# A change to a kernel

A Trainium2 kernel in raw Bass. Each change is traced through the code before it is run; then its result is given, and at the end why.

## The inputs

From the reference program:

~~~python
D_MODEL = 1024
BATCH = 1
SEQ = 256
DEPTH = 2
CHUNK = 64
PLE_DIM = 256
N_A = DEPTH // 2
N_B = DEPTH - N_A
POOL_WINDOWS = (2, 4, 8, 16)
N_POOL_GROUPS = len(POOL_WINDOWS)
POOL_GROUP_DIM = D_MODEL // N_POOL_GROUPS
POOL_WMAX = max(POOL_WINDOWS)
SB_HEADS = 16
SB_HEAD_DIM = D_MODEL // SB_HEADS
SB_SCALE = SB_HEAD_DIM ** -0.5
Q_BLOCK = 128
EPS = 1e-6
MLA_HEADS = 8
MLA_NOPE = 64
MLA_ROPE = 32
MLA_V = 64
MLA_QK = MLA_NOPE + MLA_ROPE
MLA_Q_RANK = 256
MLA_KV_RANK = 128
ROPE_THETA = 10000.0
MOBA_HEADS = 8
MOBA_HEAD_DIM = 64
MOBA_W = MOBA_HEADS * MOBA_HEAD_DIM
MOBA_BLOCK = 256
MOBA_TOPK = 3
MOBA_Q_CHUNK = 16
S5_GROUP = 16
S5_GROUPS = D_MODEL // S5_GROUP
S5_STATE = 64
S5_CHUNK = 128
DT_MIN = 1e-3
DT_MAX = 1e-1
D_FF = 4 * D_MODEL
N_EVEN = (DEPTH + 1) // 2
N_ODD = DEPTH // 2
IN_SIZES = [MLA_Q_RANK, MLA_KV_RANK, MLA_ROPE, MOBA_W, MOBA_W, MOBA_W]
IN_COLS = sum(IN_SIZES)
IN_SPLITS = [int(v) for v in np.cumsum(IN_SIZES)[:-1]]
def setup_inputs(seed=0):
    out = dict(first_inputs(seed))
    for name, value in second_inputs(seed + 1).items():
        if name != "x":
            out[name + "_2"] = value
    return out
def setup_inputs(seed=0):
    import zlib
    import numpy as np
    out = dict(_drawn_inputs(seed))
    spreads = {}
    factors = {'a_norm': 2.715,
     'a_scale': 3.822,
     'kv_norm': 5.144,
     'k_norm': 8.0,
     'b_norm': 5.034,
     'b_q_norm': 8.0,
     'mix_norm_g_2': 6.69,
     'g_cq_2': 8.0,
     'g_ckv_2': 8.0,
     'g_qn_mla_2': 8.0,
     'g_kn_mla_2': 8.0,
     'g_qn_moba_2': 8.0,
     'g_kn_moba_2': 8.0,
     'lam_re_2': 64.0,
     'lam_im_2': 34.816,
     'log_dt_2': 39.88,
     'b_re_2': 46.808,
     'b_im_2': 50.288,
     'c_re_2': 48.664,
     'c_im_2': 51.8,
     'ffn_norm_g_2': 8.0}
    for name, (base, spread) in spreads.items():
        noise = np.random.default_rng([zlib.crc32(name.encode()), seed]).standard_normal(out[name].shape)
        drawn = base * np.exp(spread * noise) if base else spread * noise
        out[name] = __import__('jax').numpy.asarray(drawn.astype(out[name].dtype))
    for name, factor in factors.items():
        out[name] = (out[name] * factor).astype(out[name].dtype)
    return out
~~~

## The kernel

This version passes the check below. Parts that the changes do not touch are left out, as marked.

~~~python
from contextlib import ExitStack
import concourse.bass as bass
from concourse import mybir
F32 = mybir.dt.float32
BF16 = mybir.dt.bfloat16
F32R = mybir.dt.float32r
ALU = mybir.AluOpType
ACT = mybir.ActivationFunctionType
AX_X = mybir.AxisListType.X
P = 128
S, D = 256, 1024
NT = S // P
# ... lines 13 to 15 left out
RING = 2
PARTS = 3
BLK = 4096
NH = 16
HD = 64
MH, MQK, MNOPE, MROPE = 8, 96, 64, 32
G, GI, GP = 64, 16, 64
GH, GQ = 2, 32
L = 8
NC = S // L
FB = 8
FC = 8
NB = FC * 2 * 4 * GI
QS = (0, 2, 1, 3)
FS = tuple(2 * QS[m % 4] + m // 4 for m in range(FC))
UG_BLOCKS = (0, 2, 1, 3)
AHEAD = 3
MOBA_TURNS = {4: ("qmoba", 0), 5: ("qmoba", 1), 6: ("kmoba", 0), 7: ("kmoba", 1)}
BIG = -1.0e30
LAG = 2
# ... lines 36 to 43 stand in the diff
            "d_skip": 8, "g_cq": 2, "g_ckv": 1, "k_norm": 1, "q_norm": 1, "qn_mla": 1, "kn_mla": 1,
            "qn_moba": 1, "kn_moba": 1}
VEC_AT = {}
for _n, _k in VEC_ROWS.items():
    VEC_AT[_n] = sum(VEC_ROWS[m] for m in VEC_AT)
NVEC = sum(VEC_ROWS.values())
CONST_COLS = {"ident": 128, "tneg": 128, "skip_at": 128, "mask_st": 128, "mask_ts": 128, "cos": 32, "sin": 32,
              "same_j": 128, "in_chunk": 16, "ramp": 32}
CONST_AT = {}
for _n, _k in CONST_COLS.items():
    CONST_AT[_n] = sum(CONST_COLS[m] for m in CONST_AT)
NCONST = sum(CONST_COLS.values())
NPOOL = 4 * 384
def constants():
# ... lines 58 to 70 left out
    half = MROPE // 2
# ... lines 72 to 77 left out
    for g, w in enumerate(WINDOWS):
# ... lines 79 to 83 left out
class Units:
    def __init__(self):
        self.at, self.bank, self.before, self.by, self.count = {}, [], [], [], []
        self.last, self.turn, self.banks, self.high = {}, 0, list(range(8)), {}
    def add(self, name, freed_by, bank=None):
        if freed_by == "av":
            self.high[name] = len(self.high) + 1
            freed_by = "v"
        if bank is None:
            bank = self.banks[self.turn % len(self.banks)]
            self.turn += 1
        q = len(self.bank)
        assert name not in self.at, name
        self.at[name] = q
        self.bank.append(bank)
        self.before.append(self.last.get(bank))
        self.by.append(freed_by)
        self.count.append(self.by.count(freed_by))
        self.last[bank] = q
    def done(self, name):
        return self.at[name] + 1
    def emptied(self, name):
        return self.count[self.at[name]]
    def freed_in_order(self, names):
        counts = sorted(self.count[self.at[name]] for name in names)
        for name, count in zip(names, counts):
# ... lines 110 to 128 left out
def plan():
# ... lines 130 to 182 left out
    for b in range(5):
        if b < 4:
            u.add(("ug", b), "v", bank=4 + b)
        if b >= 2:
            u.add(("inject", b - 2), "v", bank=2 + b)
    u.add(("inject", 3), "v", bank=7)
    for part in range(2):
        for n in (2 * part, 2 * part + 1):
            u.add(("toep", n), "", bank=n)
        for n in (2 * part, 2 * part + 1):
            u.add(("state_out", n), "v" if n == 2 else "a", bank=n)
# ... lines 194 to 196 left out
    for h in range(2):
        gemm(u, ("val", h), 1, "v")
# ... lines 199 to 201 left out
    u.freed_in_order([("T", ("ffn", 1), 0), ("T", ("ffn", 1), 1), (("val", 1), 0, 0), (("val", 1), 0, 1)])
    mlp_plan(u, 1)
    return u
def soft_plan(u):
# ... lines 206 to 210 left out
    for i in range(2 * MH + AHEAD + 1):
        if i < MH:
            u.add(("scores", i), "a", bank=i % 4)
        elif i < 2 * MH and i % 2 == 0:
# ... lines 215 to 251 left out
def loads(w):
# ... lines 253 to 256 left out
    def add(name, parts, reader):
        out.append((name, parts, reader))
# ... lines 259 to 268 left out
    two("q", b_in, 0, "q")
    for nb in range(2):
        add(("zb", nb), [(0, cols(b_in, D + 512 * nb, D + 512 * nb + 512))], (("zb", nb), 0, 1))
    two("b_out", b_out, 0, "b_out")
    two("gate1", w["ple_gate_w"][1], 0, "gate1")
    w_in = w["w_in_2"][0]
    add("wc", [(0, cols(w_in, 0, 416))], ("wc", 0, 1))
    add("wq", [(0, cols(w_in, 416, 928))], ("wq", 0, 1))
    add("lowrank", [(0, cols(w["w_uq_2"][0], 0, 768)), (1536, cols(w["w_ukv_2"][0], 0, 1024))], ("ukv", 1, 1))
    add("wk", [(0, cols(w_in, 928, 1440))], ("wk", 0, 1))
    add("wv", [(0, cols(w_in, 1440, 1952))], ("wv", 0, 1))
    two("w_o", w["w_o_2"][0], 0, "w_o")
    mlp_loads(w, add, cols, 0)
    def glu(name, h):
# ... lines 283 to 289 stand in the diff
    return out
def mlp_loads(w, add, cols, layer):
    w1, w2 = w["w_ff1_2"][layer], w["w_ff2_2"][layer]
    for i in range(FB + 1):
        if i < FB:
            add(("f1", layer, i), [(0, cols(w1, 512 * i, 512 * i + 512))], (("f1", layer, i), 0, HID_BANKS[layer] - 1))
        if i:
            add(("f2", layer, i - 1), [(0, w2[512 * (i - 1):512 * (i - 1) + 512, :].rearrange("(k p) n -> p k n", p=P))],
                ("f2", (FB - 1) * layer + i - 1) if i - 1 < FB - 1 else ("acc", layer, 3))
def program(nc, w, out):
    import numpy as np
    u = plan()
    blocks = loads(w)
    slot = {name: n % RING for n, (name, _, _) in enumerate(blocks)}
    done = u.done
    split_names = [name for name, _, _ in blocks if name[0] in SPLIT or name in SPLIT]
    split_names.insert(split_names.index(("f2", 0, FB - 1)) + 1, ("val", 0))
    order = {name: n for n, name in enumerate(split_names)}
    landed, arrived = {}, [[0, 0] for _ in range(RING)]
    for name, parts, _ in blocks:
        counts = arrived[slot[name]]
        for half in range(2 if name in order else 1):
            if name == ("u", 0) and half == 0:
                continue
            counts[half] += 16 if name in order else 16 * len(parts)
            landed[name, half] = counts[half]
    reader_of = {name: reader for name, _, reader in blocks}
    reader_of["val", 0] = (("val", 0), 0, 1)
    size = {name: 8 * 416 if name == "wc" else BLK for name in split_names}
    with ExitStack() as ctx:
        def sb(name, shape, dt=F32):
            return ctx.enter_context(nc.sbuf_tensor(name, shape, dt))
        def sem(name):
            return ctx.enter_context(nc.semaphore(name))
        ps = [ctx.enter_context(nc.psum_tensor(f"bank{i}", [P, 512], F32)) for i in range(8)]
        x = sb("x", [P, NT, D])
        h = sb("h", [P, NT, D])
        sp_hi = nc.alloc_sbuf_tensor_at("sp_hi", [P, 4, 384], F32R, offset=nc.sbuf_base)
        sp_lo = nc.alloc_sbuf_tensor_at("sp_lo", [P, 4, 384], F32R, offset=nc.sbuf_base + 4 * KC * S)
        hT = sb("hT", [P, 2, KC, S], F32R)
        hT_hi, hT_lo = hT[:, 0], hT[:, 1]
        ple_rows = nc.alloc_sbuf_tensor_at("ple_rows", [P, 2, D], F32, offset=nc.sbuf_base)
# ... lines 332 to 336 left out
        ring = sb("ring", [P, RING, BLK])
        split_at = nc.sbuf_base
        whi = sb("whi", [P, PARTS, BLK // 2], F32R)
        wlo = sb("wlo", [P, PARTS, BLK // 2], F32R)
        spare = nc.alloc_sbuf_tensor_at("spare", [P, 2, PARTS, BLK // 2], F32, offset=split_at)
# ... lines 342 to 370 left out
        block_landed = [[sem(f"block_landed{i}{half}") for half in "ab"] for i in range(RING)]
        (pe_done, act_emptied, dve_emptied, tables_landed, p_landed, pools_landed, vecs_landed,
         masks_ready, gains_ready, x_updated, ssq_ready, ms_ready, rstd_ready, headms_ready, headr_ready,
         heads_normed, logs_ready, sp_ready, lowms_ready, lowr_ready, max_ready, f2_done, halves_ready,
         dt_ready, zr_ready, exp_ready, angle_ready, sin_ready, s5_landed, inputs_scaled,
         injects_made, readouts_made, zeros_ready, zeros_stored, x_chunked, rows_ready, skips_scaled, states_ready,
         regrouped, waves_turned, waves_ready, fades_ready, gelu_ready,
         act_step, dve_step, pool_step, out_stored) = (
            sem(n) for n in (
                "pe_done", "act_emptied", "dve_emptied", "tables_landed", "p_landed",
                "pools_landed", "vecs_landed", "masks_ready", "gains_ready", "x_updated",
                "ssq_ready", "ms_ready", "rstd_ready", "headms_ready", "headr_ready",
                "heads_normed", "logs_ready", "sp_ready", "lowms_ready", "lowr_ready", "max_ready",
                "f2_done", "halves_ready", "dt_ready", "zr_ready", "exp_ready", "angle_ready",
                "sin_ready", "s5_landed", "inputs_scaled", "injects_made", "readouts_made", "zeros_ready",
                "zeros_stored", "x_chunked", "rows_ready", "skips_scaled", "states_ready", "regrouped", "waves_turned", "waves_ready", "fades_ready",
                "gelu_ready", "act_step", "dve_step", "pool_step", "out_stored"))
        toep_landed, val_landed = ([sem(f"{n}_landed{b}") for b in range(2)] for n in ("toep", "val"))
        readout_stored, taps_stored = ([sem(f"{n}_stored{b}") for b in range(2)] for n in ("readout", "taps"))
        x_half_landed = [sem(f"x_half_landed{b}") for b in range(2)]
        piece_landed = [sem(f"piece_landed{kk}") for kk in range(4)]
        ident_landed, piece_high, piece_low = (sem(n) for n in ("ident_landed", "piece_high", "piece_low"))
        ple_landed = sem("ple_landed")
        high_made, low_made, high_turned, inv_ready, gelu_high, relu_ready, first_used, exps_ready = (
            sem(n) for n in ("high_made", "low_made", "high_turned", "inv_ready", "gelu_high", "relu_ready",
                             "first_used", "exps_ready"))
        regrouped_by_act, first_gelus = sem("regrouped_by_act"), sem("first_gelus")
        sp_high, sp_low = sem("sp_high"), sem("sp_low")
        hid_made, hid_high, hid_low = sem("hid_made"), sem("hid_high"), sem("hid_low")
        gained = {"k": "kv_norm", "v": "kv_norm", "q": "b_norm", "zb": "b_norm"}
        def half_of(g):
            name = split_names[g // 2]
            n = size[name] // 2
            return name, slice(n * (g % 2), n * (g % 2) + n), (slice(None), g % PARTS, slice(0, n))
        def raw_rows(g):
            name, cols, _ = half_of(g)
            return val_rows[:, g % 2, :] if name == ("val", 0) else ring[:, slot[name], cols]
# ... lines 408 to 411 left out
        def weights(name, k, n, at=0):
            return ring[:, slot[name], at:at + k * n].rearrange("p (k n) -> p k n", k=k)
        def tok(at, n=D):
            return work[:, at:at + NT * n].rearrange("p (t n) -> p t n", t=NT)
        def bank(name):
            return ps[u.bank[u.at[name]]]
# ... lines 418 to 438 left out
        def hid_parts(n):
            return (hidT_hi, hidT_lo) if n < FB - 1 else (hT_hi, hT_lo)
# ... lines 441 to 452 left out
        ug = work[:, 2048:4096].rearrange("p (g c) -> p g c", g=G)
        states = aux[:, 0:2048].rearrange("p (x c) -> p x c", c=NC)
        spun, crossed, driven = (aux[:, 2240 + 1024 * n:3264 + 1024 * n].rearrange("p (r m c) -> p r m c", r=2, m=4)
                                 for n in range(3))
        faded = pT[:, :, :, :].rearrange("p l k s -> p (l k s)").rearrange("p (r m c) -> p r m c", r=2, m=4)
        waves = h
        fades = sig[:, :, :].rearrange("p b (x c) -> p (b x) c", c=NC)
        junk = pT[:, :, :, :].rearrange("p l c s -> p (l c s)")
        toep_slot = [(2 * order["val", 0] + part) % PARTS for part in range(2)]
        val_rows = work[:, 4096:8192].rearrange("p (b n) -> p b n", b=2)
        rmap = aux[:, 2048:2048 + NC]
        rrow = aux[:, 2080:2080 + NC].rearrange("p (t c) -> p t c", t=NT)
        yc = work[:, 0:2048].rearrange("p (f j n) -> p f j n", f=2, j=L)
        ybuf = work[:, 10240:12288].rearrange("p (c s) -> p c s", c=KC)
# ... lines 467 to 472 stand in the diff
                else:
                    sp.wait_ge(first_used, order["f2", 0, FB - 1] + 1)
                sp.wait_ge(zeros_stored, 64)
                for b in range(2):
                    sp.wait_ge(taps_stored[b], 16 * (part + 1))
                for pair in pairs:
# ... lines 479 to 486 stand in the diff
            for kk in range(4):
                sp.dma_start(ring[:, 0, 512 * kk:512 * kk + 512], first[:, kk]).then_inc(piece_landed[kk], 16)
            sp.dma_start(x[:, :, 512:D], w["x"].rearrange("b (t p) n -> p (b t) n", p=P)[:, :, 512:D])\
                .then_inc(x_half_landed[1], 16)
            sp.dma_start(ring[:, 0, BLK // 2:BLK].rearrange("p (k n) -> p k n", k=KC // 2), first[:, KC // 2:KC])\
                .then_inc(block_landed[0][1], 16)
            def ple_in(l):
                sp.dma_start(ple_rows[:, :, :], w["ple_w"][l].rearrange("(k p) n -> p k n", p=P)).then_inc(ple_landed, 16)
            for n, (name, parts, _) in enumerate(blocks):
                if n == 0:
                    continue
                if name == "w_group":
                    ple_in(0)
                if name == ("k", 0):
                    sp.wait_ge(pe_done, done(("ple0", 1, 1)))
                    ple_in(1)
                if n == 2:
                    sp.dma_start(cst[:, P:], w["tables"][:, P:]).then_inc(tables_landed, 16)
                    sp.dma_start(aux[:, 2048:2048 + NPOOL], w["pools"]).then_inc(pools_landed, 16)
                    for l in range(2):
                        sp.dma_start(p_tok[:, l], w["p"][l, 0].rearrange("(t p) n -> p t n", p=P)).then_inc(p_landed, 16)
                if name == ("readout", 1):
                    toep_in(0, (0,))
                    sp.wait_ge(pe_done, done(("wT", FC - 1, 1)))
                    for t in range(NT):
                        for nb in range(2):
                            sp.wait_ge(dve_emptied, u.emptied(("acc", 0, 2 * t + nb)))
                            at = 64 * nb + 16 * t
                            sp.dma_start(xch[at:at + 16, :, :], x[:, t, 512 * nb:512 * nb + 256]).then_inc(x_chunked, 16)
                    sp.wait_ge(x_chunked, 16 * 8)
                    toep_in(0, (1,))
                    toep_in(1)
# ... lines 519 to 524 stand in the diff
                if name in order:
                    (_, src), = parts
                    k, width = src.shape[1] // 2, src.shape[2]
                    for half in range(2):
                        if n >= RING:
                            before, _, reader = blocks[n - RING]
                            if before in order:
                                whole = size[before] != size[name] or half
                                sp.wait_ge(low_made, 2 * order[before] + (2 if whole else 1))
                            else:
                                sp.wait_ge(pe_done, done(reader))
                        dst = ring[:, slot[name], half * k * width:(half + 1) * k * width]
                        sp.dma_start(dst.rearrange("p (k n) -> p k n", k=k), src[:, half * k:(half + 1) * k])\
                            .then_inc(block_landed[slot[name]][half], 16)
                    continue
                if n >= RING:
                    before, _, reader = blocks[n - RING]
                    if before in order:
                        sp.wait_ge(low_made, 2 * order[before] + 2)
                    else:
                        sp.wait_ge(pe_done, done(reader))
# ... lines 546 to 552 stand in the diff
                        dst = dst.rearrange("p (k n) -> p k n", k=src.shape[1])
                    sp.dma_start(dst, src).then_inc(block_landed[slot[name]][0], 16)
            for t in range(NT):
                sp.wait_ge(dve_emptied, u.emptied(("acc", 1, 2 * t + 1)))
                sp.dma_start(out.rearrange("b (t p) n -> p (b t) n", p=P)[:, t], x[:, t, :]).then_inc(out_stored, 16)
            sp.wait_ge(out_stored, 16 * NT)
        @block.tensor
        def _(pe):
            def begin(name):
                before = u.before[u.at[name]]
                if before is not None and u.by[before] == "a":
                    pe.wait_ge(act_emptied, u.count[before])
                elif before is not None:
                    pe.wait_ge(dve_emptied, u.count[before])
                return bank(name)
            def emptied(name):
                if u.by[u.at[name]] == "a":
                    pe.wait_ge(act_emptied, u.emptied(name))
                else:
                    pe.wait_ge(dve_emptied, u.emptied(name))
            def weights_here(name):
                pe.wait_ge(block_landed[slot[name]][0], landed[name, 0])
            def turn(stage, src, units=range(4), width=P, chunks=8, ready=None):
                for k in units:
                    b = begin(("T", stage, k))
                    if ready:
                        ready(k)
                    for cc in range(2):
                        c = 2 * k + cc
                        if c < chunks:
                            for t in range(NT):
                                last = pe.transpose(b[0:width, cc * S + t * P:cc * S + t * P + P],
                                                    src[:, t, c * width:(c + 1) * width], ident)
                    last.then_inc(pe_done, 1)
            def three(bank_cols, parts, at, w_high, w_low, first, last):
                high, low = parts
                pe.matmul(bank_cols, high[:, at[0], at[1]], w_high, start=first, stop=False)
                pe.matmul(bank_cols, high[:, at[0], at[1]], w_low, start=False, stop=False)
                return pe.matmul(bank_cols, low[:, at[0], at[1]], w_high, start=False, stop=last)
            def part_views(g, k, width):
                _, _, at = half_of(g)
                return (v[at].rearrange("p (k n) -> p k n", n=width) for v in (whi, wlo))
            def product(stage, nb, name, width=512, turned_by=None, gelus=False, between=None, first=None, pieces=False,
                        amid=None):
                banks = [begin((stage, nb, t)) for t in range(NT)]
                for half in range(2):
                    g = 2 * order[name] + half
# ... lines 600 to 602 left out
                    for t in range(NT):
                        for kk in range(4):
# ... lines 605 to 611 left out
                            last = three(banks[t][:, 0:width], (hT_hi, hT_lo), (k, slice(t * P, t * P + P)),
# ... lines 613 to 617 left out
                        elif t:
                            last.then_inc(first_used, 1)
                        elif first:
# ... lines 621 to 627 left out
            def early_products(count):
                for _ in range(count):
                    pe.matmul(ps[7][:, 0:P], allneg[:, :], allneg[:, :], start=True, stop=True, skip_group_check=True)
# ... lines 631 to 653 left out
            for g in range(4):
                b = begin(("pool", g))
                emptied(("u", g // 2, 1))
                for cc in range(2):
                    c = 2 * g + cc
                    pe.matmul(b[:, cc * S:cc * S + REACH], u_tok[:, 0, c * P:(c + 1) * P], pools[:, g, 0:REACH],
                              start=(cc == 0), stop=False, skip_group_check=True)
                    last = pe.matmul(b[:, cc * S + P:(cc + 1) * S], u_tok[:, 1, c * P:(c + 1) * P],
                                     pools[:, g, S:S + P], start=False, stop=True, skip_group_check=True)
                last.then_inc(pe_done, 1)
            weights_here("w_group")
            wg = ring[:, slot["w_group"], 0:2048].rearrange("p (g k n) -> p g k n", g=4, k=2)
# ... lines 666 to 707 left out
            def stick_logits(c):
                pair = [begin(("logits", 2 * c + odd)) for odd in range(2)]
# ... lines 710 to 712 left out
                for b, r in zip(pair, rows):
                    pe.matmul(b[:, 0:S], kT[r, c, 0:P], qT[r, c, :], start=True, stop=False, skip_group_check=True)
                for b, r in zip(pair, rows):
                    pe.matmul(b[:, S:S + P], kT[r, c, P:S], qT[r, c, P:S], start=False, stop=False,
                              skip_group_check=True)
                for b in pair:
                    pe.matmul(b[:, 0:P], bf[:, 0, :], bf[:, 1, :], start=False, stop=False, skip_group_check=True)
                    pe.matmul(b[:, S:S + P], bf[:, 0, :], bf[:, 1, :], start=False, stop=False,
                              skip_group_check=True).then_inc(pe_done, 1)
            def stick_logs(n):
                b = bank(("loga", n))
                pe.wait_ge(sp_ready, n + 1)
                pe.matmul(b[:, P:S], allneg[:, :], sps[:, n % 4, S:S + P], start=False, stop=False,
                          skip_group_check=True)
                pe.wait_ge(sp_high, n + 1)
                pe.matmul(b[:, 0:384], tneg_r[:, :], sp_hi[:, n % 4, :], start=False, stop=False, skip_group_check=True)
                pe.wait_ge(sp_low, n + 1)
                pe.matmul(b[:, 0:384], tneg_r[:, :], sp_lo[:, n % 4, :], start=False, stop=True,
                          skip_group_check=True).then_inc(pe_done, 1)
# ... lines 732 to 771 left out
            for nb in range(2):
                weights_here("lowrank")
                wkv = ring[:, slot["lowrank"], 1536 + 512 * nb:2048 + 512 * nb]
# ... lines 775 to 786 left out
            def score_masks(i, b):
                pe.matmul(b[:, 0:P], bf[:, 0, :], bf[:, 2, :], start=False, stop=False, skip_group_check=True)
                pe.matmul(b[:, S:S + P], bf[:, 0, :], bf[:, 2, :], start=False, stop=True,
                          skip_group_check=True).then_inc(pe_done, 1)
            def mla_scores(i):
# ... lines 792 to 795 left out
                pe.matmul(b[:, 0:P], tq[0:MQK, i, 0:P], tk[0:MQK, i, 0:P], start=True, stop=False, skip_group_check=True)
                pe.matmul(b[:, P:P + S], tq[0:MQK, i, P:S], tk[0:MQK, i, :], start=False, stop=False,
                          skip_group_check=True)
                score_masks(i, b)
            def moba_scores(i):
                pair = [begin(("scores", i + odd)) for odd in range(2)]
# ... lines 802 to 806 left out
                for b, r in zip(pair, rows):
                    pe.matmul(b[:, 0:P], tq[r, c, 0:P], tk[r, c, 0:P], start=True, stop=False, skip_group_check=True)
                for b, r in zip(pair, rows):
                    pe.matmul(b[:, P:P + S], tq[r, c, P:S], tk[r, c, :], start=False, stop=False, skip_group_check=True)
                for odd, b in enumerate(pair):
# ... lines 812 to 830 left out
            for i in range(2 * MH + AHEAD + 1):
                if i < MH:
                    mla_scores(i)
                elif i < 2 * MH and i % 2 == 0:
# ... lines 835 to 849 left out
            def hidden(layer, i, ready):
                name = ("f1", layer, i)
                banks = [begin((name, 0, n)) for n in range(HID_BANKS[layer])]
                for half in range(2):
                    g = 2 * order[name] + half
                    w_high, w_low = part_views(g, 4, 512)
                    pe.wait_ge(low_made, g + 1)
                    for c in range(4):
# ... lines 858 to 860 left out
                        for kk in range(4):
# ... lines 862 to 864 left out
                            if HID_BANKS[layer] == 4:
                                pe.matmul(b[:, :], w_high[:, kk, cols], hT[:, :, k, :], start=k == 0, stop=False,
                                          skip_group_check=True)
                            else:
                                pe.matmul(b[:, at:at + S], w_high[:, kk, cols], hT_hi[:, k, :],
                                          start=k == 0 and at == 0, stop=False, skip_group_check=True)
                                pe.matmul(b[:, at:at + S], w_high[:, kk, cols], hT_lo[:, k, :], start=False, stop=False,
                                          skip_group_check=True)
                            last = pe.matmul(b[:, at:at + S], w_low[:, kk, cols], hT_hi[:, k, :], start=False,
                                             stop=k == KC - 1, skip_group_check=True)
                        if half and (HID_BANKS[layer] == 4 or c % 2):
                            last.then_inc(pe_done, 1)
                        elif half == 0 and c == 3:
                            last.then_inc(first_used, 1)
                        elif half == 0 and c == 1 and i == 0:
# ... lines 880 to 882 left out
            def mlp(layer, ready):
                acc = [ps[k] for k in range(4)]
                for i in range(FB + 1):
# ... lines 886 to 888 left out
                    elif layer == 0:
# ... lines 890 to 892 left out
                    if i == FB:
                        halves = [tuple(part_views(2 * order[("f2", layer, n)] + half, 2, D)) for half in range(2)]
                        pe.wait_ge(low_made, 2 * order[("f2", layer, n)] + 1)
                        pe.wait_ge(hid_low, 2 * (FB * layer + n) + 1)
                        for t in range(NT):
                            for nb in range(2):
                                cols = slice(nb * 512, nb * 512 + 512)
                                for k in range(4):
                                    if k == 2 and t == 0 and nb == 0:
                                        pe.wait_ge(low_made, 2 * order[("f2", layer, n)] + 2)
# ... lines 903 to 909 left out
                    elif i:
                        for half in range(2):
                            g = 2 * order[("f2", layer, n)] + half
# ... lines 913 to 946 left out
            def constant_products(name, count):
                idle = begin(name)
                for _ in range(count):
                    pe.matmul(idle[:, :], hT_hi[:, 0, 0:P], hT_hi[:, 0:2, :].rearrange("p c s -> p (c s)"), start=True,
                              stop=True, skip_group_check=True)
            constant_products(("ug", 0), KEEP[0])
# ... lines 953 to 957 left out
            constant_products(("ug", 0), KEEP[1])
# ... lines 959 to 966 left out
            def inject_product(n):
                b = begin(("inject", n))
# ... lines 969 to 984 left out
            def tap_product(n):
                b = begin(("toep", n))
                part, half = n // 2, n % 2
                wt = [spare[:, pair, toep_slot[part], :].rearrange("p (s j m h o) -> p s j m h o", s=4, j=L, m=2, h=GH)
                      for pair in range(2)]
                for s in range(4):
                    for q in range(4):
                        rows = slice(32 * QS[q], 32 * QS[q] + 32)
                        last = pe.matmul(b[rows, s * P:(s + 1) * P].rearrange("p (j o) -> p j o", j=L),
                                         ug[:, GQ * half + 8 * QS[q] + 4 * part + s, :], wt[q // 2][:, s, :, q % 2, half, :],
                                         start=(s == 0), stop=False, skip_group_check=True)
                last.then_inc(pe_done, 1)
            def read_out(part, halves, quarters):
                wr = weights(("readout", part), 32, P)
                for s in range(4):
                    for r in range(2):
                        for half in halves:
                            rows = slice(GP * half, GP * half + GP)
                            for q in quarters:
                                to = slice(32 * QS[q], 32 * QS[q] + 32)
                                last = pe.matmul(bank(("state_out", 2 * part + half))[to, s * P:(s + 1) * P],
                                                 states[rows, 8 * (4 * part + q) + 4 * r + s, :], wr[rows, 8 * q + 4 * r + s, :],
                                                 start=False, stop=(r == 1), skip_group_check=True)
                            if s == 3 and r == 1 and q == 3:
                                last.then_inc(pe_done, 1)
            def state_turn(n):
                b = begin(("state_outT", n))
                half = n // 2
                for part in range(2):
                    emptied(("state_out", 2 * part + half))
                for jj in range(4):
                    last = pe.transpose(b[:, jj * P:(jj + 1) * P], yc[:, half, 4 * (n % 2) + jj, :], ident)
                last.then_inc(pe_done, 1)
            for part in range(2):
                pe.wait_ge(toep_landed[part], 16 * 8)
                for half in range(GH):
                    tap_product(2 * part + half)
                weights_here(("readout", part))
                if part == 0:
                    pe.wait_ge(states_ready, 1)
# ... lines 1025 to 1030 stand in the diff
                    read_out(1, (0, 1), (2, 3))
            for n in range(4):
                state_turn(n)
            for hh in range(2):
                for name in ("val", "gate"):
                    product((name, hh), 0, (name, hh), gelus=(name, hh) == ("val", 0), between=(
                        lambda: turn(("ffn", 1), x, units=(0, 1), ready=x_gated(8))) if (name, hh) == ("gate", 1) else None)
            mlp(1, x_gated(8))
        @block.scalar
        def _(act):
            steps_done = [0]
            def link(ins):
                steps_done[0] += 1
                ins.then_inc(act_step, 1)
# ... lines 1045 to 1048 left out
            def copy_out(name, dst, src=None, scale=1.0, func=ACT.Copy):
                b = filled(name)
                act.activation(dst, b[:, :] if src is None else src, func, scale=scale).then_inc(act_emptied, 1)
            def turned_out(stage, pairs, units=(1, 3), width=P):
                for k in units:
                    b = filled(("T", stage, k))
                    for n, (dst, name, one) in enumerate(pairs):
                        if name is None:
                            ins = act.activation(dst[0:width, 2 * k:2 * k + 2, :].rearrange("p c s -> p (c s)"),
                                                 b[0:width, :], ACT.Copy)
                            continue
# ... lines 1060 to 1064 left out
            def turned_high(stage, name, units=range(4)):
                for k in units:
                    b = filled(("T", stage, k))
                    if name is None:
                        ins = act.activation(hT_hi[:, 2 * k:2 * k + 2, :].rearrange("p c s -> p (c s)"), b[:, :], ACT.Copy)
                    else:
                        for cc in range(2):
                            ins = act.activation(hT_hi[:, 2 * k + cc, :], b[:, cc * S:cc * S + S], ACT.Copy,
                                                 scale=gain(name, 2 * k + cc))
                    ins.then_inc(high_turned, 1)
            def fill(g):
                name, cols, at = half_of(g)
                if name == ("val", 0):
                    act.wait_ge(val_landed[g % 2], 16)
                    act.wait_ge(pe_done, done(("toep", 2 * (g % 2) + 1)))
                else:
                    act.wait_ge(block_landed[slot[name]][g % 2], landed[name, g % 2])
                if g >= PARTS:
                    before, second = split_names[(g - PARTS) // 2], (g - PARTS) % 2
                    if not second:
                        act.wait_ge(first_used, order[before] + 1)
                    elif reader_of[before][0] == "f2":
# ... lines 1087 to 1089 left out
                if name[0] in gained:
                    for kk in range(4):
                        n = slice(512 * kk, 512 * kk + 512)
                        ins = act.activation(whi[at][:, n], ring[:, slot[name], cols][:, n], ACT.Copy,
# ... lines 1094 to 1097 left out
            def refill(name, half):
                g = 2 * order[name] + half + PARTS
# ... lines 1100 to 1118 left out
            for half in range(2):
                if half:
                    act.wait_ge(block_landed[0][1], 16)
                for kk in range(4):
# ... lines 1123 to 1127 left out
                    act.activation(whi[:, half, n], ring[:, 0, 2048 * half + 512 * kk:2048 * half + 512 * kk + 512], ACT.Copy)\
# ... lines 1129 to 1361 left out
            for n in (0, 1, 3):
                if n == 3:
                    refill(("f2", 0, FB - 2), 1)
                b = filled(("state_out", n))
                part, half = n // 2, n % 2
                dst = yc[:, half, :, 64 * part:64 * part + 64].rearrange("p j (g o) -> p j g o", g=4)
                act.activation(dst, b[:, :].rearrange("p (g j o) -> p j g o", g=4, j=L), ACT.Copy).then_inc(act_emptied, 1)
            for n in range(4):
# ... lines 1370 to 1373 left out
                if n == 0:
                    act.activation(yv[:, :, 0:2], from_bank[:, :, 0:2], ACT.Gelu_apprx_tanh)
                    late = (yv, from_bank)
                    continue
                if n == 1:
                    act.activation(yv[:, :, 0:2], from_bank[:, :, 0:2], ACT.Gelu_apprx_tanh).then_inc(first_gelus, 1)
                    act.wait_ge(first_gelus, 1)
                    act.activation(hT_hi[:, 0:2, :], ybuf[:, 0:2, :], ACT.Copy).then_inc(gelu_high, 1)
                    for to, src in (late, (yv, from_bank)):
                        act.activation(to[:, :, 2:4], src[:, :, 2:4], ACT.Gelu_apprx_tanh).then_inc(act_emptied, 1)
                else:
                    act.activation(yv, from_bank, ACT.Gelu_apprx_tanh).then_inc(act_emptied, 1)
                if n % 2:
                    act.wait_ge(act_emptied, u.emptied(("state_outT", n)))
                    for c in (4 * half, 4 * half + 2):
                        if c:
                            act.activation(hT_hi[:, c:c + 2, :], ybuf[:, c:c + 2, :], ACT.Copy).then_inc(gelu_high, 1)
# ... lines 1391 to 1393 left out
            for hh in range(2):
                refill(("val", hh), 0)
                refill(("val", hh), 1)
# ... lines 1397 to 1405 left out
        def _(dve):
# ... lines 1407 to 1414 left out
            def emptied(name):
                dve.wait_ge(act_emptied, u.emptied(name))
            def turned_out(stage, pairs, units=(0, 2), width=P, chunks=8):
                for k in units:
                    b = filled(("T", stage, k))
                    for n, (dst, name, one) in enumerate(pairs):
                        if name is None:
                            ins = dve.tensor_copy(dst[0:width, 2 * k:2 * k + 2, :].rearrange("p c s -> p (c s)"),
                                                  b[0:width, :])
                            continue
# ... lines 1425 to 1429 left out
            def turned_low(stage, name, units=range(4)):
                for k in units:
                    b = bank(("T", stage, k))
                    dve.wait_ge(high_turned, u.high[("T", stage, k)])
                    for cc in range(2):
                        c = 2 * k + cc
                        ins = dve.scalar_tensor_tensor(out=hT_lo[:, c, :], in0=b[:, cc * S:cc * S + S],
                                                       scalar=1.0 if name is None else gain(name, c), in1=hT_hi[:, c, :],
                                                       op0=ALU.mult, op1=ALU.subtract)
                    ins.then_inc(dve_emptied, 1)
            def fill(g):
                name, cols, at = half_of(g)
                dve.wait_ge(high_made, g + 1)
                if name[0] in gained:
                    for kk in range(4):
                        n = slice(512 * kk, 512 * kk + 512)
                        ins = dve.scalar_tensor_tensor(out=wlo[at][:, n], in0=ring[:, slot[name], cols][:, n],
# ... lines 1447 to 1451 left out
            def refill(name, half):
                g = 2 * order[name] + half + PARTS
                if g < 2 * len(split_names):
                    fill(g)
            def refill_piece(name, half, kk):
                g = 2 * order[name] + half + PARTS
                _, _, at = half_of(g)
# ... lines 1459 to 1518 left out
            def spin_pair(pair):
                cosines, sines = (waves[:, k, 512 * pair:512 * pair + 512].rearrange("p (m c) -> p m c", m=4) for k in range(2))
                both = [v.unsqueeze(1).broadcast_to([P, 2, 4, 128]) for v in (cosines, sines)]
                for odd in range(2):
                    name = ("inject", 2 * pair + odd)
# ... lines 1524 to 1527 left out
                    if pair == odd == 0:
                        scaled_chunks(3)
                dve.wait_ge(dve_emptied, u.emptied(("inject", 2 * pair + 1)))
                dve.tensor_tensor(driven[:, 0], spun[:, 0], crossed[:, 0], ALU.add)
                link(dve.tensor_tensor(driven[:, 1], spun[:, 1], crossed[:, 1], ALU.subtract))
                fade = fades[:, 16 * pair:16 * pair + 16, :].rearrange("p x c -> p (x c)")
# ... lines 1534 to 1537 left out
                for m in (slice(0, 2), slice(2, 4)) if pair else (slice(0, 4),):
                    dve.tensor_tensor(spun[:, :, m], faded[:, :, m], both[0][:, :, m], ALU.mult)
                    link(dve.tensor_tensor(crossed[:, :, m], faded[:, ::-1, m], both[1][:, :, m], ALU.mult))
                    for r, op in enumerate((ALU.subtract, ALU.add)):
                        one, two = (v[:, r, m].rearrange("p m (q c) -> p m q c", c=NC)[:, :, :, 0:NC - 1]
                                    for v in (spun, crossed))
                        to = states[:, 32 * pair:32 * pair + 32, :].rearrange("p (m r q) c -> p r m q c", m=4, r=2)[:, r, m, :, 1:NC]
                        ins = dve.tensor_tensor(to, one, two, op)
                    ins.then_inc(states_ready, 1)
                    dve.wait_ge(states_ready, (2 if m.start == 0 else 3) if pair else 1)
            def s5_powers():
# ... lines 1549 to 1576 left out
                for m in (1, 2, 4):
                    ar, ai = re[:, 0:m, :], im[:, 0:m, :]
                    br, bi = (v[:, m - 1:m, :].broadcast_to([P, m, GQ]) for v in (re, im))
                    for n, (p1, p2) in enumerate(((ar, br), (ai, bi), (ar, bi), (ai, br))):
# ... lines 1581 to 1625 left out
            def s5_taps(f):
                for half in range(GH):
                    b = filled(("taps", f, half))
                    pair = f // 2
                    if pair >= 2:
                        dve.wait_ge(taps_stored[pair % 2], 16 * (pair // 2))
                    elif pair:
# ... lines 1633 to 1635 left out
                    to = taps[:, pair % 2, :].rearrange("p (k m h o) -> p k m h o", k=L, m=2, h=GH)[:, :, f % 2, half, :]
# ... lines 1637 to 1644 left out
            for half in range(2):
                for kk in range(4):
# ... lines 1647 to 1649 left out
                    raw = ring[:, 0, 2048 * half + 512 * kk:2048 * half + 512 * kk + 512]
# ... lines 1651 to 1725 left out
            def half_scale(tokens, nb):
                qh, _, n = half_heads(tokens, nb)
# ... lines 1728 to 1819 left out
            def rotate(a1, a2, out1, out2, n, spread):
                cs, sn = (const(name).rearrange("p (t c) -> p t c", t=NT) for name in ("cos", "sin"))
                part = [ropes[:, k, :, 0:n, :] for k in range(4)]
                if n > 1:
                    cs, sn = (a.unsqueeze(2).broadcast_to([P, NT, n, 16]) for a in (cs, sn))
                else:
                    part = [a[:, :, 0, :] for a in part]
                for o, a, c in zip(part, (a1, a2, a1, a2), (cs, sn, sn, cs)):
                    ins = dve.tensor_tensor(o, a, c, ALU.mult)
                link(ins)
                if spread:
                    part = [a.unsqueeze(2).broadcast_to([P, NT, MH, 16]) for a in part]
                dve.tensor_tensor(out1, part[0], part[1], ALU.subtract)
                link(dve.tensor_tensor(out2, part[2], part[3], ALU.add))
# ... lines 1834 to 1840 left out
            def row_squares(name):
                buf, _, width = rows_of(name)
                link(dve.tensor_tensor(squares[:, 0:16 * width].rearrange("p (n c) -> p n c", n=16), buf, buf, ALU.mult))
            def row_sums(name):
                _, n, width = rows_of(name)
# ... lines 1846 to 1919 left out
            def squared(layer, i):
                before = FB * HID_BANKS[0] * layer + HID_BANKS[layer] * i
                for n in range(HID_BANKS[layer]):
                    b = bank((("f1", layer, i), 0, n))
                    dve.wait_ge(relu_ready, before + n + 1)
                    if HID_BANKS[layer] == 2:
                        pair = hid[:, 2 * n:2 * n + 2, :].rearrange("p c s -> p (c s)")
                        dve.tensor_tensor(pair, b[:, :], pair, ALU.mult).then_inc(dve_emptied, 1)
                        continue
                    dve.tensor_tensor(hid[:, n, :], b[:, 0:S], hid[:, n, :], ALU.add).then_inc(dve_emptied, 1)
                    if n >= 2:
                        k = n - 2
                        pair = hid[:, 2 * k:2 * k + 2, :]
                        dve.wait_ge(dve_emptied, u.emptied((("f1", layer, i), 0, 2 * k + 1)))
                        dve.scalar_tensor_tensor(out=pair, in0=pair, scalar=0.0, in1=pair, op0=ALU.max, op1=ALU.mult)\
# ... lines 1935 to 1990 left out
            for pair in range(2):
                spin_pair(pair)
            b = filled(("state_out", 2))
# ... lines 1994 to 1996 left out
            for n in range(4):
# ... lines 1998 to 2000 left out
                dve.tensor_tensor(hT_lo[:, 2 * n:2 * n + 2, :], ybuf[:, 2 * n:2 * n + 2, :], hT_hi[:, 2 * n:2 * n + 2, :],
                                  ALU.subtract).then_inc(gelu_ready, 1)
            refill(("f2", 0, FB - 1), 1)
            for hh in range(2):
                refills(("val", hh))
# ... lines 2006 to 2008 left out
                for t in range(NT):
                    gate_in((("gate", hh), 0, t), t, hh, bank((("val", hh), 0, t))[:, :], (("val", hh), 0, t))
# ... lines 2011 to 2014 left out
        def _(pool):
# ... lines 2016 to 2036 left out
            for k, n in enumerate((slice(0, 16), slice(0, 16), slice(16, 32), slice(16, 32))):
# ... lines 2038 to 2043 left out
            for pair in range(FC // 2):
                pool.dma_start(w["scratch_taps"][pair, :, 0:512], taps[:, 1, :]).then_inc(zeros_stored, 16)
            def store_taps(pair):
                pool.wait_ge(dve_emptied, u.emptied(("taps", 2 * pair + 1, 1)))
                pool.dma_start(w["scratch_taps"][pair, :, 512:1024], taps[:, pair % 2, :]).then_inc(taps_stored[pair % 2], 16)
            for f in range(FC):
# ... lines 2050 to 2074 left out
                pool.dma_start(w["scratch_readout"][:, 1024 * f:1024 * f + 1024]
# ... lines 2076 to 2097 left out
def kernel(**inputs):
# ... lines 2099 to 2124 left out
    for name, shape in (("readout", (P, 2 * BLK)), ("taps", (FC // 2, P, 1024))):
# ... lines 2126 to 2130 left out
~~~

## The check

Each version is built for the chip and then run in the instruction-level simulator with its race detector on. The run must end, and the outputs must be finite and agree with the reference within bounds. A version can fail by a data race, a semaphore race, a deadlock, NaN or inf, wrong values, a read of memory that it has not written, or a refusal by the build. The simulator fills memory that was never written with NaN and refuses most reads of bytes that still belong to an earlier tile.

## Change 1, to the kernel above

~~~diff
--- before.py
+++ after.py
@@ -36,8 +36,9 @@
 HID_BANKS = (2, 2)
 LATE_TURN = 1
 REACH = 144
+ABREAST = 4
 WARM, HOLD = 9, 5
-KEEP = (18, 5)
+KEEP = (18, 5, 8)
 SPLIT = ("u", "za", "a_out", "gate0", "k", "v", "q", "zb", "b_out", "gate1", "wc", "wq", "wk", "wv", "w_o",
          "val", "gate", "f1", "f2")
 VEC_ROWS = {"a_norm": 8, "a_scale": 8, "kv_norm": 8, "b_norm": 8, "mix0": 8, "ffn0": 8, "mix1": 8, "ffn1": 8,
@@ -283,7 +284,8 @@
         base = 512 * h + (D if name == "gate" else 0)
         add((name, h), [(0, cols(w["w_glu_2"][0], base, base + 512))], ((name, h), 0, 1))
     for half in range(2):
-        add(("readout", half), [(0, w["scratch_readout"][:, half * BLK:half * BLK + BLK])], ("state_out", 2 * half + 1))
+        add(("readout", half), [(1024 * q, w["scratch_readout"][:, half * BLK + 1024 * q:half * BLK + 1024 * q + 1024])
+                                for q in range(4)], ("state_out", 2 * half + 1))
     for name, h in (("gate", 0), ("val", 1), ("gate", 1)):
         glu(name, h)
     mlp_loads(w, add, cols, 1)
@@ -467,6 +469,7 @@
         block = ctx.enter_context(nc.Block())
         @block.sync
         def _(sp):
+            rows_sent = [0, 0]
             def toep_in(part, pairs=(0, 1)):
                 if part == 0:
                     sp.wait_ge(f2_done, FB - 1)
@@ -479,8 +482,16 @@
                     for s in range(4):
                         rows = bass.AP(tensor=w["scratch_taps"].tensor, ap=[[1024, GI], [64, L], [1, 512]],
                                        offset=((2 * part + pair) * P + 32 * s) * 1024 + 64)
+                        n = rows_sent[part]
+                        if part == 0 and n >= 4:
+                            sp.wait_ge(toep_landed[0], 16 * max(4, n - ABREAST + 1))
+                        elif part and n < ABREAST:
+                            sp.wait_ge(toep_landed[0], 16 * (8 - ABREAST + n + 1))
+                        elif part:
+                            sp.wait_ge(toep_landed[1], 16 * (n - ABREAST + 1))
                         sp.dma_start(spare[:, pair, toep_slot[part], 512 * s:512 * s + 512], rows)\
                             .then_inc(toep_landed[part], 16)
+                        rows_sent[part] += 1
             first = blocks[0][1][0][1]
             sp.dma_start(x[:, :, 0:512], w["x"].rearrange("b (t p) n -> p (b t) n", p=P)[:, :, 0:512])\
                 .then_inc(x_half_landed[0], 16)
@@ -519,6 +530,7 @@
                 if name == ("gate", 0):
                     sp.wait_ge(pe_done, done(("inject", 3)))
                     for half in range(2):
+                        sp.wait_ge(block_landed[slot["readout", 1]][0], landed[("readout", 1), 0] - 16 * (1 - half))
                         sp.dma_start(val_rows[:, half, :].rearrange("p (k n) -> p k n", k=KC // 2),
                                      w["w_glu_2"][0][512 * half:512 * half + 512, 0:512].rearrange("(k p) n -> p k n", p=P))\
                             .then_inc(val_landed[half], 16)
@@ -546,7 +558,12 @@
                 if name[0] == "readout":
                     for b in range(2):
                         sp.wait_ge(readout_stored[b], 32 * (name[1] + 1))
-                for at, src in parts:
+                for q, (at, src) in enumerate(parts):
+                    if name == ("readout", 1):
+                        if q < 2:
+                            sp.wait_ge(toep_landed[1], 16 * (6 + q))
+                        else:
+                            sp.wait_ge(block_landed[slot[name]][0], landed[name, 0] - 16 * (5 - q))
                     rows, cols = src.shape[0], src.shape[1] * (src.shape[2] if len(src.shape) > 2 else 1)
                     dst = ring[0:rows, slot[name], at:at + cols]
                     if len(src.shape) > 2:
@@ -1025,6 +1042,10 @@
                     for half in range(GH):
                         read_out(0, (half,), range(4))
                 else:
+                    emptied(("inject", 1))
+                    for _ in range(KEEP[2]):
+                        pe.matmul(bank(("inject", 0))[:, :], hT_hi[:, 0, 0:P], hT_hi[:, 0:2, :].rearrange("p c s -> p (c s)"),
+                                  start=True, stop=True, skip_group_check=True)
                     pe.wait_ge(states_ready, 2)
                     read_out(1, (0, 1), (0, 1))
                     pe.wait_ge(states_ready, 3)
~~~

### Trace

1. Hunks in order.
- Constants: `ABREAST = 4`; `KEEP` gains a third entry, 8.
- `loads`: each `("readout", half)` becomes four parts of 1024 columns at ring offsets 0, 1024, 2048 and 3072.
- SP: `rows_sent = [0, 0]`, a Python counter for each `toep_in` part.
- `toep_in`: waits on `toep_landed[0]` or `toep_landed[1]` before each row DMA into `spare`.
- `("gate", 0)`: a wait on `block_landed[slot["readout", 1]][0]` before each half of `val_rows`.
- Unsplit parts loop: for `("readout", 1)`, waits on `toep_landed[1]` and then on `block_landed`.
- PE: `emptied(("inject", 1))` and eight matmuls into the bank of `("inject", 0)`, reading `hT_hi`.

2. Readout split. Do four parts still tile the block? For half 1, the source columns are 4096 + 1024q to 4096 + 1024q + 1024, q = 0..3, ending at 8192. The scratch tensor is `(P, 2 * BLK)` = 8192 columns wide. The destinations cover 0 to 4096 of the slot. `len(src.shape)` is 2, so no rearrange runs. The bytes are the same as before.

3. Counts. Readout is absent from `SPLIT`, so `counts[half] += ... 16 * len(parts)` adds 64 to entry 0, and four DMAs add 16 each. `weights_here(("readout", part))` waits for `landed[name, 0]`, which is the full total. Later blocks in that slot accumulate from the same table. PE reads the data only after all four parts, so the data wait holds.

4. PE fillers: which bank? In `plan`, `bank=2 + b` with b = 2 gives `("inject", 0)` bank 4, and `("inject", 1)` has bank 5. The state_out groups lie in banks 0 to 3, and `start=True` clears bits in bank 4 only. Could DVE still be reading bank 4? `emptied(("inject", 1))` waits on `dve_emptied` up to that unit's count. `spin_pair` visits odd = 0 before odd = 1, and `count` for inject 1 exceeds that for inject 0, so bank 4 has been given up. The plan lines for state_outT are left out, but `state_turn` comes later on PE, and the Trainium skill's PSUM and TensorE pages say matmuls start and complete in program order. A later consumer waits on `pe_done`, which those later transposes raise.

5. Can that new wait hang? Part 0 has already executed `pe.wait_ge(states_ready, 1)`. DVE raises it after `dve.wait_ge(dve_emptied, u.emptied(("inject", 2 * pair + 1)))` for pair 0. The count has therefore been reached before the new wait.

6. Filler operands. Stationary `hT_hi[:, 0, 0:P]` is 128 by 128; the moving view is 2 × 256 = 512 columns; the output is 512 fp32, one bank. These are the same forms as in `constant_products`. The last printed producer of `hT_hi` is the final hidden part, through `hid_parts(7)`. The next printed writer is ACT's `act.activation(hT_hi[:, 0:2, :], ybuf[:, 0:2, :], ACT.Copy)`. It follows reads of state_outT banks, which PE fills after the fillers. Aliases in lines 332 to 336 are left out and carry no weight here. No printed line races.

7. `toep_in` part 0. First call, pair 0: n = 0, 1, 2, 3, no new wait, four DMAs, each adding 16 to `toep_landed[0]`. Second call, pair 1: n = 4 gives `16 * max(4, 1)` = 64. Only four DMAs have been issued, so 64 is their full total and only one set of increments reaches it. At n = 5, 6 and 7 the value is `max(4, 2..4)` = 4, again 64, already reached before row 4 was issued. Part 0 is unambiguous. When it ends, rows 4, 5, 6 and 7 may all be in flight on `toep_landed[0]`.

8. `toep_in(1)`. At n = 0 the branch `elif part and n < ABREAST` waits for `16 * (8 - 4 + 0 + 1)` = 80. The known floor is 64. The missing 16 can come from row 4, 5, 6 or 7, or from a mixture of their engines' single increments. Is there any line that orders those four? Between n = 4 and n = 7 SP waits only for 64. The head waits of `toep_in(1)` are on `first_used`, `zeros_stored` and `taps_stored`, none of which follows from a row landing. Could the shared SP queue order them? The Trainium skill's DMA page says completion is not FIFO for an issuing engine, and that an intermediate value does not tell which bytes have landed when DMAs share a semaphore. So value 80 can be met by different increments.

9. Remaining trips. n = 1 and 2 wait for 96 and 112, with the same ambiguity. n = 3 waits for 128, the full total and clean. By then rows 0 to 2 of part 1 are in flight on `toep_landed[1]`. n = 4 waits for `16 * 1` on `toep_landed[1]` with four DMAs outstanding: ambiguous. The middle trip n = 5 waits for 32 with row 4 also out, and n = 7 for 64 with rows 0 to 6 issued: both ambiguous.

10. Does any data depend on those values? PE takes `pe.wait_ge(toep_landed[part], 16 * 8)`, the full total, and each row has its own 512-column destination in `spare`. An early pass only loosens the throttle, so no stale value follows. The fault is in the semaphore use itself.

11. Readout 1 and val. q = 0 waits for `toep_landed[1]` at 96 and q = 1 at 112, with up to eight rows issued: partial again. q = 2 waits for `landed - 48` with parts 0 and 1 both in flight, and q = 3 for `landed - 32` with three. The val half 0 wait is `landed - 16` with four parts issued; half 1 waits for the full total. Same kind.

12. Hang on SP? The largest targets are 128 on `toep_landed[0]`, 112 on `toep_landed[1]` and the full `landed` total. Each belongs to DMAs issued earlier, which need nothing further from SP. No cycle appears.

13. Contrast with the printed waits before the change. Pieces have `piece_landed` for each kk, val halves have separate semaphores, and split blocks have an a and a b semaphore. `x_chunked` is awaited at 16 × 8, `zeros_stored` at 64 and `toep_landed` at 128, all full totals. Those give no cover for a partial wait over concurrent DMAs.

14. Weighing. The split, counts, fillers and bank 4 hold on the printed lines, and results would stay right. The first fault met is the wait for 80 on `toep_landed[0]` at the start of `toep_in(1)`, where four unordered DMAs can each supply the increment. It is in the program's structure on every schedule. The forecast is a report of a semaphore race; the doubt is whether the detector faults a wait used only as a throttle.

Verdict before the run: it fails with a semaphore race (chance of passing: 23 in 100).

### Result

The version failed with a semaphore race.

~~~text
SemaphoreRace: SP (I-281) waits for semaphore $151 toep_landed0 >= 80, which can be met by SP (I-269) (incremented it to 80) and also by SP (I-275) (incremented it to 128): on hardware the wait may pass after either.
~~~

## Trying a fix

Step 8 found this wait: SP (I-281) asks for 80 on `toep_landed0`, which I-269 at 80 or I-275 at 128 can meet. Steps 9 and 11 found its siblings. One semaphore per row in flight, and one readout 1 part out at a time, make each wait exact.

~~~diff
--- before.py
+++ after.py
@@ -388,5 +388,6 @@
                 "zeros_stored", "x_chunked", "rows_ready", "skips_scaled", "states_ready", "regrouped", "waves_turned", "waves_ready", "fades_ready",
                 "gelu_ready", "act_step", "dve_step", "pool_step", "out_stored"))
-        toep_landed, val_landed = ([sem(f"{n}_landed{b}") for b in range(2)] for n in ("toep", "val"))
+        toep_landed, val_landed = ([sem(f"{n}_landed{b}") for b in range(count)]
+                                   for n, count in (("toep", ABREAST), ("val", 2)))
         readout_stored, taps_stored = ([sem(f"{n}_stored{b}") for b in range(2)] for n in ("readout", "taps"))
         x_half_landed = [sem(f"x_half_landed{b}") for b in range(2)]
@@ -483,13 +484,9 @@
                         rows = bass.AP(tensor=w["scratch_taps"].tensor, ap=[[1024, GI], [64, L], [1, 512]],
                                        offset=((2 * part + pair) * P + 32 * s) * 1024 + 64)
-                        n = rows_sent[part]
-                        if part == 0 and n >= 4:
-                            sp.wait_ge(toep_landed[0], 16 * max(4, n - ABREAST + 1))
-                        elif part and n < ABREAST:
-                            sp.wait_ge(toep_landed[0], 16 * (8 - ABREAST + n + 1))
-                        elif part:
-                            sp.wait_ge(toep_landed[1], 16 * (n - ABREAST + 1))
+                        n = 8 * part + rows_sent[part]
+                        if n >= ABREAST:
+                            sp.wait_ge(toep_landed[n % ABREAST], 16 * (n // ABREAST))
                         sp.dma_start(spare[:, pair, toep_slot[part], 512 * s:512 * s + 512], rows)\
-                            .then_inc(toep_landed[part], 16)
+                            .then_inc(toep_landed[n % ABREAST], 16)
                         rows_sent[part] += 1
             first = blocks[0][1][0][1]
@@ -561,8 +558,7 @@
                 for q, (at, src) in enumerate(parts):
                     if name == ("readout", 1):
-                        if q < 2:
-                            sp.wait_ge(toep_landed[1], 16 * (6 + q))
-                        else:
-                            sp.wait_ge(block_landed[slot[name]][0], landed[name, 0] - 16 * (5 - q))
+                        sp.wait_ge(toep_landed[q], 16 * 16 // ABREAST)
+                        if q:
+                            sp.wait_ge(block_landed[slot[name]][0], landed[name, 0] - 16 * (4 - q))
                     rows, cols = src.shape[0], src.shape[1] * (src.shape[2] if len(src.shape) > 2 else 1)
                     dst = ring[0:rows, slot[name], at:at + cols]
@@ -1034,5 +1030,6 @@
                 last.then_inc(pe_done, 1)
             for part in range(2):
-                pe.wait_ge(toep_landed[part], 16 * 8)
+                for lane in toep_landed:
+                    pe.wait_ge(lane, 16 * 8 * (part + 1) // ABREAST)
                 for half in range(GH):
                     tap_product(2 * part + half)
~~~

Each row semaphore has one DMA out, and SP awaits its total before reusing it. PE waits for 32, then 64, on all four; later increments follow SP's wait for 32. Readout parts run singly, so the val wait at `landed - 16` is exact too. Two more semaphores should fit. The remaining risks are a left-out use of `toep_landed` and a fault of the fillers in bank 4 or `hT_hi` that the race hid. Chance of passing: 85 in 100.

The patched version passed the check.

The pass confirms that the patched version has no race that the check finds; it was not run on a chip. The patch cures the fault. "Readout parts run singly" holds for readout 1 only: readout 0's four parts go out together and are awaited in full. The patch gives up the overlap of two readout 1 parts. The run tested the hunks together, and none is proven alone.

## Why change 1 failed

The message names two increments that can meet one wait. The rule for equal DMA increments such as these is that an increment that a wait did not count must be ordered after the wait or after the increments that it counted. The wait for 80 counts I-269, the fifth row of part 0, and not I-275, the eighth; SP issues I-275 before the wait, and nothing orders its increment after that of I-269. The Trainium skill's DMA page gives the ground, since completion is not FIFO per issuing engine. Before the change, the waits on `toep_landed` were for full totals.

On a chip an early pass would only loosen the throttle: PE waits for 128, the full total, and each row has its own 512 columns. By the code no data is harmed, though this was not run on a chip.

The trace in hindsight. The forecast before the run was right. Step 8 decided it, and step 10 holds: the data stays whole. Step 1 is wrong that a wait stands before each row DMA: the first four rows of part 0 have none, as step 7 finds. The result settles step 14's doubt: the checker does fault a wait used only as a throttle.

The message names none of the partial waits of steps 9 and 11. The patched version makes them exact or replaces them; the wait at `landed - 16` before val half 0 stands unchanged, because SP has already waited for that value before the last readout 1 part goes out.

Step 6 left aliases in omitted lines open; the patched version keeps those fillers and passed.

To carry over. When a change waits for a partial count on a semaphore that several DMAs share, list the increments that each wait does not count: if one is ordered neither after the wait nor after the increments that the wait counts, it is a semaphore race even when no data depends on it.
